# A change to a kernel

A Trainium2 kernel in raw Bass. Each change is traced through the code before it is run; then its result is given, and at the end why.

## The inputs

From the reference program:

~~~python
D_MODEL = 1024
BATCH = 1
SEQ = 512
DEPTH = 1
DEC_BATCH = 1
DEC_SEQ = 32
PAST_LEN = 256
CHUNK = 64
Q_BLOCK = 128
HEAD_DIM = 64
N_HEADS_A = 8
N_HEADS_B = 8
WIDTH_A = N_HEADS_A * HEAD_DIM
WIDTH_B = N_HEADS_B * HEAD_DIM
IDX_HEADS = 8
IDX_DIM = 64
TOPK_MAX = 256
ROPE_THETA = 500000.0
EPS = 1e-6
NEG_INF = -1e30
D_IN = 4 * WIDTH_A + IDX_HEADS * IDX_DIM + IDX_DIM + IDX_HEADS + 4 * WIDTH_B + 2 * D_MODEL
kernel_name = "dsa_stickbreaking_gated_hybrid_step"
_drawn_inputs = setup_inputs
def setup_inputs(seed: int = 0) -> dict:
    key = jax.random.key(seed)
    ks = jax.random.split(key, 16)
    nrm = lambda k, shape, scale: jax.random.normal(k, shape, jnp.float32) * scale
    return {
        "x_prompt": nrm(ks[0], (BATCH, SEQ, D_MODEL), 1.0),
        "x_sample": nrm(ks[1], (DEC_BATCH, DEC_SEQ, D_MODEL), 1.0),
        "cache_a_k": nrm(ks[2], (DEPTH, DEC_BATCH, PAST_LEN, N_HEADS_A, HEAD_DIM), 1.0),
        "cache_a_v": nrm(ks[3], (DEPTH, DEC_BATCH, PAST_LEN, N_HEADS_A, HEAD_DIM), 1.0),
        "cache_idx_k": nrm(ks[4], (DEPTH, DEC_BATCH, PAST_LEN, IDX_DIM), 1.0),
        "cache_b_k": nrm(ks[5], (DEPTH, DEC_BATCH, PAST_LEN, N_HEADS_B, HEAD_DIM), 1.0),
        "cache_b_v": nrm(ks[6], (DEPTH, DEC_BATCH, PAST_LEN, N_HEADS_B, HEAD_DIM), 1.0),
        "norm_g": 1.0 + nrm(ks[7], (DEPTH, D_MODEL), 0.02),
        "w_in": nrm(ks[8], (DEPTH, D_MODEL, D_IN), D_MODEL ** -0.5),
        "q_norm_g": 1.0 + nrm(ks[9], (DEPTH, HEAD_DIM), 0.02),
        "k_norm_g": 1.0 + nrm(ks[10], (DEPTH, HEAD_DIM), 0.02),
        "idx_k_norm_g": 1.0 + nrm(ks[11], (DEPTH, IDX_DIM), 0.02),
        "w_a_out": nrm(ks[12], (DEPTH, WIDTH_A, D_MODEL), WIDTH_A ** -0.5),
        "w_b_out": nrm(ks[13], (DEPTH, WIDTH_B, D_MODEL), WIDTH_B ** -0.5),
        "w_o": nrm(ks[14], (DEPTH, D_MODEL, D_MODEL), D_MODEL ** -0.5),
    }
def setup_inputs(seed=0):
    import zlib
    import numpy as np
    out = dict(_drawn_inputs(seed))
    spreads = {}
    factors = {'cache_b_k': 3.033, 'norm_g': 2.844, 'q_norm_g': 8.0, 'idx_k_norm_g': 2.759}
    for name, (base, spread) in spreads.items():
        noise = np.random.default_rng([zlib.crc32(name.encode()), seed]).standard_normal(out[name].shape)
        drawn = base * np.exp(spread * noise) if base else spread * noise
        out[name] = __import__('jax').numpy.asarray(drawn.astype(out[name].dtype))
    for name, factor in factors.items():
        out[name] = (out[name] * factor).astype(out[name].dtype)
    return out
~~~

## The kernel

This version passes the check below. Parts that the changes do not touch are left out, as marked.

~~~python
from contextlib import ExitStack
import numpy as np
import concourse.bass as bass
from concourse import mybir
F32 = mybir.dt.float32
F32R = mybir.dt.float32r
BF16 = mybir.dt.bfloat16
ALU = mybir.AluOpType
ACT = mybir.ActivationFunctionType
AX = mybir.AxisListType
P = 128
D = 1024
KC = D // P
SEQ, DEC, PAST = 512, 32, 256
NT = SEQ + DEC
HALF_NT = NT // 2
H, HD = 8, 64
PAIRS = H // 2
W = H * HD
# ... lines 20 to 24 left out
KEYS = SEQ + SKEYS
EPS = 1e-6
NEG = -1e30
TAKEN = -3e38
ROT = HD // 4
HR = ROT // 2
UC = 256
TILES = [(0, P), (P, P), (2 * P, P), (3 * P, P), (SEQ, DEC)]
QA, KA, VA, UA, QI = (W * i for i in range(5))
KI = QI + W
# ... lines 35 to 39 left out
KW = HD + H
FIRST = KW + W
FIRST_AT = NT + 1
# ... lines 43 to 45 left out
KIND = {"vb": "tm", "ka": "tm", "qa": "tm", "va": "tm", "kb": "fm", "qb": "fm", "ub": "fm", "ua": "fm"}
COL = {"vb": VB, "kb": KB, "qb": QB, "ka": KA, "qa": QA, "va": VA, "ua": UA, "ub": UB}
UNITS = [(n, KIND[n[:2]]) for n in ("vb0", "vb1", "ka0", "ka1", "kb0", "kb1", "qb0", "qb1", "ub0", "qa0", "qa1", "ub1",
                                    "ua0", "ua1", "va0", "va1")]
N_PROJ = len(UNITS)
EARLY_GATES = 2
# ... lines 52 to 54 left out
FAST = [f"gate{d}" for d in range(3, D // P)]
# ... lines 56 to 58 left out
U = {name: i for i, (name, _) in enumerate(UNITS)}
GROUPS = []
# ... lines 61 to 105 left out
    elif _g in PRE_B:
        BANK.append((6, 7, 2, 3)[PRE_B.index(_g) % 4])
    elif _g in B_FILL:
        BANK.append((7, 2, 3)[B_FILL.index(_g) % 3])
    elif _g in POST_B:
        BANK.append((7, 6)[POST_B.index(_g) % 2])
    elif _g in A_FILL:
# ... lines 113 to 118 left out
    return sum(1 for k in range(g + 1) if ON_ACT[k] == act)
# ... lines 120 to 124 left out
def unit_cols(u):
    return 2 * EC * P if UNITS[u][1] == "mix" else KC * UC
# ... lines 127 to 133 stand in the diff
    return sum(UNITS[v][1] == "tm" for v in range(U[name] + 1))
def big_index(u):
    return sum(kind != "mix" for _, kind in UNITS[:u])
ITEMS = ([("iq", p) for p in range(PAIRS)] + [("ik", 0), ("is", 0)]
# ... lines 138 to 144 left out
SUM_FIRST = 6
DOTS = [(h, b) for b in SCORED[:3] for h in range(H)] + [(0, "s"), (4, "s")]
# ... lines 147 to 153 stand in the diff
QUARTER = KC * UC // 4
SLOT = 7 * QUARTER
PRODUCTS = [("p1", "b11", "x11", "a"), ("p5", "t1", "s1", "b"), ("p6", "t2", "s2", "a"), ("p3", "b22", "s4", "b"),
# ... lines 157 to 162 stand in the diff
def build(nc, x_kw_qi, cache_a_k, cache_a_v, cache_idx_k, cache_b_k, cache_b_v, q_norm_g, k_norm_g,
          idx_k_norm_g, rope_const, w_units, w_mixes,
          y_fm, new_a_k_p, new_a_v_p, new_idx_k_p, new_b_k_fm, new_b_v_p,
          new_a_k_s, new_a_v_s, new_idx_k_s, new_b_v_s):
    with ExitStack() as ctx:
        place = [(nc.sbuf_base + 63) // 64 * 64]
        def sb_at(name, cols, dt, at):
            return nc.alloc_sbuf_tensor_at(name, [P, cols], dt, offset=at)
        def sb(name, cols, dt=F32):
            at = place[0]
            place[0] += (4 * cols + 31) // 32 * 32
            return sb_at(name, cols, dt, at)
        def sem(name):
            return ctx.enter_context(nc.semaphore(name))
# ... lines 177 to 182 stand in the diff
        whi = by(2, sb("whi", 2 * KC * UC, F32R)[:, :])
        wlo = by(2, sb("wlo", 2 * KC * UC, F32R)[:, :])
        at_v = place[0]
        vals = by(7, sb("vals", 7 * W)[:, :])
        at_q = place[0]
# ... lines 188 to 191 left out
        at_tm = place[0]
# ... lines 193 to 197 left out
        at_wk = place[0]
# ... lines 199 to 254 left out
        v_flat = sb_at("gates_v", 7 * W, F32, at_v)[:, :]
        gates = ([by(2, wk_flat[:, c:c + 2 * NT]) for c in (4096, 4096 + 2 * NT, 0, 2 * NT, 4 * NT)]
                 + [by(2, v_flat[:, c:c + 2 * NT]) for c in (0, 2 * NT, 4 * NT)])
        ohi_a = by(PAIRS, sb_at("ohi_a", PAIRS * NT, F32R, at_tm)[:, :])
# ... lines 259 to 265 stand in the diff
            s_hi[n] = by(KC // 2, sb_at(f"{n}_hi", half_x, F32R, at_tm + 8 * k * half_x)[:, :])
            s_lo[n] = by(KC // 2, sb_at(f"{n}_lo", half_x, F32R, at_tm + 8 * k * half_x + 4 * half_x)[:, :])
        s_sum = {n: by(KC // 2, v) for n, v in (("s1", wk_flat[:, 4096:4096 + half_x]),
                                                ("s2", wk_flat[:, 4096 + half_x:4096 + 2 * half_x]),
                                                ("s4", q_flat[:, PAIRS * NT:PAIRS * NT + half_x]),
                                                ("s3", q_flat[:, PAIRS * NT + half_x:PAIRS * NT + 2 * half_x]))}
        assert at_tm + 24 * half_x <= at_wk
        for n, c, h in (("x11", 0, 0), ("x12", 4, 0), ("s3", 0, 1), ("x22", 4, 1)):
# ... lines 274 to 279 stand in the diff
        assert at_q + 8 * SLOT <= at_tm and at_whi + 8 * SLOT <= at_v
        PS = ctx.enter_context(nc.psum_tensor("PS", [P, 8 * 512], F32))
        ps = by(8, PS[:, :])
        flat = PS[:, :]
# ... lines 284 to 292 stand in the diff
        f_hi0, chunk_done, xs_scaled, xn_hi, xn_lo = (
            sem(n) for n in ("f_hi0", "chunk_done", "xs_scaled", "xn_hi", "xn_lo"))
        kw_done, kw_raw_out, qi_done, qi_out, qi_rows = (
            sem(n) for n in ("kw_done", "kw_raw_out", "qi_done", "qi_out", "qi_rows"))
        r_wide_ready, rb_done, rb_out = (sem(n) for n in ("r_wide_ready", "rb_done", "rb_out"))
        sample_rows, group_done, group_act, group_dve = (
            sem(n) for n in ("sample_rows", "group_done", "group_act", "group_dve"))
        kw_tr, kw_out, ki_ss, ki_rs, i_rows = (sem(n) for n in ("kw_tr", "kw_out", "ki_ss", "ki_rs", "i_rows"))
        item_done, item_hi, item_lo, item_out = (sem(n) for n in ("item_done", "item_hi", "item_lo", "item_out"))
        dot_done, relu_done, acc_done = (sem(n) for n in ("dot_done", "relu_done", "acc_done"))
        topk_step, bias_done, bias_rep = (sem(n) for n in ("topk_step", "bias_done", "bias_rep"))
        k_rows, q_rows = sem("k_rows"), sem("q_rows")
        squared, summed_up, rooted, neg_done = (sem(n) for n in ("squared", "summed_up", "rooted", "neg_done"))
        z_begun, z_done, sig_done, scan_done, a_done, at_done, at_out, pv_done, pv_out = (
            sem(n) for n in ("z_begun", "z_done", "sig_done", "scan_done", "a_done", "at_done", "at_out", "pv_done", "pv_out"))
        lg_done, mx_done, e_done, p_done, pt_done, pt_out, av_done, av_out = (
            sem(n) for n in ("lg_done", "mx_done", "e_done", "p_done", "pt_done", "pt_out", "av_done", "av_out"))
        u_sig, o_hi, o_lo, q_turned = (sem(n) for n in ("u_sig", "o_hi", "o_lo", "q_turned"))
        gates_done, gates_sig, mix_done, mix_used, mixed, m_hi, m_lo = (
            sem(n) for n in ("gates_done", "gates_sig", "mix_done", "mix_used", "mixed", "m_hi", "m_lo"))
        s_summed, s_high, s_low, s3_moved, s3_high, s3_low = (
# ... lines 314 to 324 stand in the diff
        def rows_s(ap):
            return ap.rearrange("a b s h d -> (a b s) (h d)") if len(ap.shape) == 5 else ap.rearrange("a b s d -> (a b s) d")
        def halved(h):
            return slice(HALF_NT * h, HALF_NT * (h + 1))
# ... lines 329 to 338 left out
        def gates_counted(d, f):
            return 2 * (d - EARLY_GATES) + f + 1
        block = ctx.enter_context(nc.Block())
        @block.sync
        def _(sp):
            def load_unit(name):
                uu = U[name]
                if uu >= 2 and UNITS[uu - 2][1] == "fast":
                    sp.wait_ge(f_lo_done, len(PARTS) * (fast_index(uu - 2) + 1))
# ... lines 348 to 354 stand in the diff
                if c >= 2:
                    sp.wait_ge(x_in[max(c - 3, 0)], 16)
                sp.dma_start(stage(c), x_kw_qi[c]).then_inc(x_in[c], 16)
            load_unit("vb0")
            sp.dma_start(rope, rope_const).then_inc(const_in, 16)
            sp.dma_start(gk[:, 0, :], q_norm_g).then_inc(const_in, 16)
            sp.dma_start(gk[:, 1, :], k_norm_g).then_inc(const_in, 16)
            sp.dma_start(gk[:, 2, :], idx_k_norm_g).then_inc(const_in, 16)
            load_unit("vb1")
            sp.dma_start(past_i, cache_idx_k).then_inc(cache_i_in, 16)
# ... lines 365 to 367 left out
            sp.dma_start(vals[:, 4:6, :], rows_p(cache_b_v)).then_inc(cache_bv_in, 16)
# ... lines 369 to 394 left out
            sp.dma_start(kT[:, :, SEQ:SEQ + PAST], cache_a_k).then_inc(cache_ak_in, 16)
            load_unit("gate0")
            sp.wait_ge(pv_done, N_STEPS)
            sp.dma_start(vals[:, 4:6, :], rows_p(cache_a_v)).then_inc(cache_av_in, 16)
            load_unit("gate1")
            sp.wait_ge(sample_rows, sample_units("va1"))
            group_out_wait(sp, LAST_GROUP[U["va1"]])
            sp.dma_start(rows_p(new_a_v_p), vals[:, 0:4, :]).then_inc(st_va, 16)
            sp.dma_start(rows_s(new_a_v_s), vals[0:DEC, 6, :]).then_inc(st_va, 16)
# ... lines 404 to 418 stand in the diff
                sp.wait_ge(s, 32)
        @block.tensor
        def _(pe):
            PASSES = ((0, 0), (0, 1), (1, 0))
            xpart, wpart, fpart = (xhi, xlo), (whi, wlo), (fhi, flo)
# ... lines 424 to 444 left out
            for b in range(2):
                mm = pe.matmul(ps[0:2 * DEC, 4, :], xst[:, 0, :], fpart[b][:, 0, KW:FIRST], start=(b == 0), stop=False)
            mm.then_inc(chunk_done, 1)
            for c in range(1, KC):
                pe.wait_ge(x_lo, c + 1)
                pe.wait_ge(f_lo, c + 1)
                for h in range(2):
                    for k, (a, b) in enumerate(PASSES):
                        mm = pe.matmul(ps[0:KW, 6 + h, 0:HALF_NT], fpart[b][:, c, 0:KW], xpart[a][:, c, halved(h)],
# ... lines 454 to 469 left out
                for t, (t0, n) in enumerate(TILES[0:4]):
                    for k, (a, b) in enumerate(PASSES):
                        mm = pe.matmul(ps[:, t, :], xpart[a][:, c, t0:t0 + n], fpart[b][:, c, KW:FIRST],
# ... lines 473 to 480 left out
                for b in range(2):
                    mm = pe.matmul(ps[0:2 * DEC, 4, :], xst[:, c, :], fpart[b][:, c, KW:FIRST],
# ... lines 483 to 744 left out
            def fast_gate(i):
                banks = FAST_BANKS[i % 2]
                for n, form, block_, b in PRODUCTS:
                    part = [form in p for p in PARTS].index(True)
# ... lines 749 to 776 left out
                    opens = n in ("p1", "p5", "p2")
                    for c in range(KC // 2):
                        for k, (a, w) in enumerate(PASSES):
                            mm = pe.matmul(ps[:, banks[b], 0:HALF_NT], weights_of(i, form, w)[:, c, :],
# ... lines 781 to 785 left out
            mpart = (mhi, mlo)
            def o_of(part, br, c):
                return olo[:, PAIRS * br + c, :] if part else (ohi_b if br else ohi_a)[:, c, :]
            def mix(d):
                uu = U[f"mix{d}"]
                pe.wait_ge(w_lo, direct_index(uu) + 1)
                if d == 0:
                    pe.wait_ge(f_dve, 3 * len(FAST))
                elif d == 1:
                    pe.wait_ge(f_act, 4 * len(FAST))
                else:
                    pe.wait_ge(mix_used, d - 1)
                for br in (1, 0):
                    for h in range(2):
                        k = 0
                        for c in range(EC):
                            if d == 0 and h == 0:
                                pe.wait_ge(o_lo, PAIRS * (1 - br) + c + 1)
                            for a, b in PASSES:
                                mm = pe.matmul(ps[:, MIX_BANK[d] + 2 * br + h, 0:HALF_NT],
# ... lines 806 to 837 stand in the diff
            def link(ins):
                chain[0] += 1
                ins.then_inc(act_chain, 1)
                act.wait_ge(act_chain, chain[0])
            def w_high(name):
                uu = U[name]
                act.wait_ge(raw_ready[uu % 2], raw_count(uu))
                if uu >= 2:
                    v = uu - 2
                    kind, d = UNITS[v][1], UNITS[v][0][3:]
                    if v < GROUPED:
                        act.wait_ge(group_done, LAST_GROUP[v] + 1)
# ... lines 850 to 860 stand in the diff
            for c in range(KC):
                if c == 0:
                    act.wait_ge(x0_in, 16)
                    act.activation(xhi[:, 0, halved(0)], x_of(0)[:, halved(0)], ACT.Copy, scale=gain_of(0)).then_inc(x_hi0, 1)
# ... lines 865 to 868 left out
                if c == 0:
                    act.activation(xhi[:, 0, halved(1)], x_of(0)[:, halved(1)], ACT.Copy, scale=gain_of(0)).then_inc(x_hi, 1)
# ... lines 871 to 913 left out
            def evacuate(g):
                uu, part = GROUPS[g]
# ... lines 916 to 1129 left out
            def fast_high(i, part):
# ... lines 1131 to 1141 left out
                first = PARTS[part][0]
                o, n = QUARTER * FORMS[first], QUARTER * len(PARTS[part])
                if first in QUAD:
                    src = raw[:, uu % 2, QUARTER * QUAD[first]:QUARTER * QUAD[first] + n]
                else:
                    act.wait_ge(t_done, 3 * i + (1 if first == "t1" else 3))
                    src = slots_t[i % 2][:, o:o + n]
# ... lines 1149 to 1169 left out
            for i in range(len(FAST)):
# ... lines 1171 to 1182 left out
                taken(i, "p4", 0, 1)
                if i < EARLY_GATES:
                    group_out_wait(act, LAST_GROUP[U[f"gate{i}"]])
                    act.activation(gates[i], gates[i], ACT.Sigmoid).then_inc(gates_sig, 2)
                act.wait_ge(f_dve, 3 * i + 3)
# ... lines 1188 to 1199 stand in the diff
            def link(ins):
                chain[0] += 1
                ins.then_inc(dve_chain, 1)
                dve.wait_ge(dve_chain, chain[0])
            def w_low(name):
# ... lines 1205 to 1211 stand in the diff
                    dve.wait_ge(f_in, 16)
                    dve.tensor_copy(fhi[:, 0, :], first_of(0)).then_inc(f_hi0, 1)
                    dve.wait_ge(x_hi0, 1)
                dve.wait_ge(x_hi, c + 1)
                dve.scalar_tensor_tensor(xlo[:, c, :], x_of(c), gain_of(c), xhi[:, c, :].bitcast(F32),
                                         ALU.mult, ALU.subtract).then_inc(x_lo, 1)
# ... lines 1218 to 1221 left out
                dve.tensor_tensor(flo[:, c, :], first_of(c), fhi[:, c, :].bitcast(F32), ALU.subtract).then_inc(f_lo, 1)
# ... lines 1223 to 1561 left out
                dve.tensor_copy(s3_sum, s_sum["s3"]).then_inc(s3_moved, 1)
# ... lines 1563 to 1573 left out
                dve.tensor_tensor(t["t2"], q[QUAD["b22"]], t["t1"], ALU.subtract).then_inc(t_done, 1)
                dve.wait_ge(t_done, 2)
                dve.tensor_tensor(t["t4"], q[QUAD["b21"]], t["t2"], ALU.subtract).then_inc(t_done, 1)
# ... lines 1577 to 1602 left out
            def fast_low(i, part):
# ... lines 1604 to 1606 left out
                uu, first = U[FAST[i]], PARTS[part][0]
                o, n = QUARTER * FORMS[first], QUARTER * len(PARTS[part])
                lo, hi = slots_lo[i % 2][:, o:o + n], slots_hi[i % 2][:, o:o + n].bitcast(F32)
                if first in QUAD:
                    src = raw[:, uu % 2, QUARTER * QUAD[first]:QUARTER * QUAD[first] + n]
                else:
                    src = slots_t[i % 2][:, o:o + n]
# ... lines 1614 to 1620 left out
            dve.tensor_tensor(s_lo["s3"], s3_sum, s_hi["s3"].bitcast(F32), ALU.subtract).then_inc(s3_low, 1)
# ... lines 1622 to 1632 left out
            def weight_sums(i):
# ... lines 1634 to 1642 left out
                both = slots_t[i % 2][:, QUARTER * FORMS["t1"]:QUARTER * (FORMS["t1"] + 2)]
# ... lines 1644 to 1646 left out
                dve.tensor_tensor(t["t2"], q[QUAD["b22"]], t["t1"], ALU.subtract).then_inc(t_done, 1)
                dve.wait_ge(t_done, 3 * i + 2)
                dve.tensor_tensor(t["t4"], q[QUAD["b21"]], t["t2"], ALU.subtract).then_inc(t_done, 1)
            for i in range(len(FAST)):
# ... lines 1651 to 1654 left out
                added(i, "p3", 3, 1, 0)
                next_low(i, 2)
                added(i, "p7", 2, 1, 1)
                if i >= 1:
                    o_low(i - 1)
                next_low(i, 3)
# ... lines 1661 to 1689 stand in the diff
            def link(ins):
                chain[0] += 1
                ins.then_inc(pool_chain, 1)
                pool.wait_ge(pool_chain, chain[0])
# ... lines 1694 to 1757 left out
            for t in range(N_STEPS + 2):
# ... lines 1759 to 1761 left out
                for k in range(2):
                    filled(mine[k])
                    if Q_SQUARE + 2 <= 2 * t + k < Q_SQUARE + 7:
# ... lines 1765 to 1770 stand in the diff
         (1, 1, SEQ, H, HD), (1, 1, SEQ, H, HD), (1, 1, SEQ, HD), (P, PAIRS, NT), (1, 1, SEQ, H, HD),
         (1, 1, DEC, H, HD), (1, 1, DEC, H, HD), (1, 1, DEC, HD), (1, 1, DEC, H, HD)]
def rope_tables():
    half = HR
    freq = np.float32(500000.0) ** (-np.arange(half, dtype=np.float32) / np.float32(half))
    pos = np.zeros((5, P), np.float32)
# ... lines 1777 to 1782 left out
def by_partition(w):
    rows, cols = w.shape
    return w.reshape(rows // P, P, cols).transpose(1, 0, 2)
def laid_out(inputs):
    w_in, w_a, w_b, w_o = (np.asarray(inputs[n])[0] for n in ("w_in", "w_a_out", "w_b_out", "w_o"))
    tokens = np.concatenate([np.asarray(inputs["x_prompt"])[0], np.asarray(inputs["x_sample"])[0]], axis=0)
    gains = np.asarray(inputs["norm_g"]).reshape(D, 1)
    first = np.concatenate([gains, tokens.T, w_in[:, KI:KI + KW], w_in[:, QI:QI + W]], axis=1)
    units = []
    for name, kind in UNITS:
        if kind in ("tm", "fm"):
            c = COL[name[:2]] + UC * int(name[2])
            units.append(by_partition(w_in[:, c:c + UC]))
        elif kind == "fast":
            c = P * int(name[4:])
            a, b = (by_partition(w_in[:, k + c:k + c + P]) for k in (GA, GB))
            units.append(np.concatenate([a[:, 0:4], b[:, 0:4], b[:, 4:8], a[:, 4:8]], axis=1).reshape(P, KC, UC))
        elif kind == "gate":
            c = P * int(name[4:])
# ... lines 1802 to 1808 stand in the diff
    index_keys = np.asarray(inputs["cache_idx_k"])[0, 0].T
    mixes = [by_partition(np.concatenate([w[:, P * d:P * d + P] for w in (w_a, w_b)], axis=0)) for d in range(D // P)]
    return {"x_kw_qi": first.reshape(KC, P, CHUNK_COLS), "w_units": np.stack(units).reshape(len(units), P, KC * UC),
            "w_mixes": np.stack(mixes).reshape(D // P, P, 2 * EC * P), "rope_const": rope_tables(),
            "cache_a_k": keys("cache_a_k"), "cache_b_k": keys("cache_b_k"),
            "cache_idx_k": np.concatenate([index_keys, index_keys], axis=0)}
def kernel(**inputs):
# ... lines 1816 to 1820 left out
    for name in _INS:
# ... lines 1822 to 1828 left out
        args.append(nc.dram_tensor(f"in_{name}", a.shape, mybir.dt.from_np(a.dtype), kind="ExternalInput").ap())
    for i, shape in enumerate(_OUTS):
        args.append(nc.dram_tensor(f"out_{i}", shape, F32, kind="ExternalOutput").ap())
# ... lines 1832 to 1836 left out
    _, a_k, a_v, i_k, _, b_v, a_k_s, a_v_s, i_k_s, b_v_s = outs
# ... lines 1838 to 1840 left out
~~~

## The check

Each version is built for the chip and then run in the instruction-level simulator with its race detector on. The run must end, and the outputs must be finite and agree with the reference within bounds. A version can fail by a data race, a semaphore race, a deadlock, NaN or inf, wrong values, a read of memory that it has not written, or a refusal by the build. The simulator fills memory that was never written with NaN and refuses most reads of bytes that still belong to an earlier tile.

## Change 1, to the kernel above

~~~diff
--- before.py
+++ after.py
@@ -127,7 +127,7 @@
 def raw_count(u):
     return 16 * (u // 2 + 1)
 def direct_index(u):
-    return sum(kind != "fast" for _, kind in UNITS[:u])
+    return sum(kind not in ("fast", "out") for _, kind in UNITS[:u])
 def fast_index(u):
     return sum(kind == "fast" for _, kind in UNITS[:u])
 def sample_units(name):
@@ -147,7 +147,6 @@
 DOT_BANKS = 4
 ROUNDS = {3: TOPK_P // 8, 2: TOPK_P // 8, 1: TOPK_P // 8, "s": TOPK_S // 8}
 MIX_BANK = [4, 0, 4, 0, 4, 0, 4, 0]
-OUT_BANK = [4, 5, 6, 7, 0, 1, 2, 3]
 FORMS = {"b11": 0, "t1": 1, "t3": 2, "t2": 3, "t4": 4, "b22": 5, "b21": 6}
 QUAD = {"b11": 0, "b12": 1, "b22": 2, "b21": 3}
 PARTS = [("b11",), ("t1", "t3"), ("t2", "t4"), ("b22", "b21")]
@@ -157,6 +156,27 @@
             ("p7", "t3", "s3", "a"), ("p2", "b21", "x12", "c"), ("p4", "t4", "x22", "a")]
 AT = {n: k + 1 for k, (n, _, _, _) in enumerate(PRODUCTS)}
 SUM_STEPS = (0, 1, 3)
+OUTS = D // UC
+K_HALVES = ((0, 1, 4, 5), (2, 3, 6, 7))
+M_FORMS = ("s1", "s2", "s4", "s3")
+LAST_SUMS = {"s3": 1, "s1": 2, "s2": 3, "s4": 4}
+FIRST_OUT = [("p1", "b11", "x11", "a"), ("p2", "b21", "x12", "c"), ("p4", "t4", "x22", "d"), ("p5", "t1", "s1", "b"),
+             ("p6", "t2", "s2", "a"), ("p3", "b22", "s4", "b"), ("p7", "t3", "s3", "a")]
+OUT_BANKS = [{"a": 4, "b": 5, "c": 6, "d": 7}, {"a": 0, "b": 1, "c": 2}]
+FIRST_TAKEN = [("p1", 0, 0), ("p2", 0, 0), ("p4", 0, 1), ("p5", 1, 1), ("p6", 1, 0), ("p3", 1, 0), ("p7", 0, 1), ("p7", 1, 1)]
+LATER_TAKEN = [("p1", 0, 0), ("p5", 1, 1), ("p6", 1, 0), ("p3", 1, 0), ("p7", 1, 1), ("p2", 0, 0), ("p4", 0, 1)]
+def out_products(o):
+    return PRODUCTS if o else FIRST_OUT
+def out_taken(o):
+    return LATER_TAKEN if o else FIRST_TAKEN
+def taken_by(o, k):
+    return (len(FIRST_TAKEN) + len(LATER_TAKEN) * (o - 1) if o else 0) + k + 1
+def product_at(o, product):
+    return len(PRODUCTS) * o + [n for n, _, _, _ in out_products(o)].index(product) + 1
+def taken_last(o, product):
+    return taken_by(o, max(k for k, (n, _, _) in enumerate(out_taken(o)) if n == product))
+def m_form(pair, form):
+    return len(M_FORMS) * pair + M_FORMS.index(form) + 1
 FAST_BANKS = [{"a": 0, "b": 2, "c": 4}, {"a": 1, "b": 3, "c": 5}]
 def n_keys(b):
     return SKEYS if b == "s" else P * (b + 1)
@@ -177,6 +197,7 @@
         def by(c, ap):
             return ap.rearrange("p (c n) -> p c n", c=c)
         xhi = by(KC, sb("xhi", KC * NT, F32R)[:, :])
+        at_xlo = place[0]
         xlo = by(KC, sb("xlo", KC * NT, F32R)[:, :])
         raw = by(2, sb("raw", 2 * KC * UC)[:, :])
         at_whi = place[0]
@@ -259,7 +280,7 @@
         ohi_b = by(PAIRS, sb_at("ohi_b", PAIRS * NT, F32R, at_bias)[:, :])
         olo = by(2 * PAIRS, sb_at("olo", 2 * PAIRS * NT, F32R, at_o)[:, :])
         mhi, mlo = xhi, xlo
-        res = by(KC, sb_at("res", KC * NT, F32, at_q)[:, :])
+        res = [gates[d] for d in (0, 1, 4, 5)]
         half_x = KC // 2 * HALF_NT
         s_hi, s_lo = {}, {}
         for k, n in enumerate(("s1", "s2", "s4")):
@@ -274,6 +295,13 @@
             s_hi[n] = xhi[:, c:c + KC // 2, HALF_NT * h:HALF_NT * (h + 1)]
             s_lo[n] = xlo[:, c:c + KC // 2, HALF_NT * h:HALF_NT * (h + 1)]
         s3_sum = by(KC // 2, bias[:, 0:half_x])
+        s1_at = [at_wk + 4 * NT, at_wk + 12 * NT, at_v + 12 * NT, at_v + 20 * NT]
+        s1_hi = [sb_at(f"ms1_hi{k}", HALF_NT, F32R, at)[:, :] for k, at in enumerate(s1_at)]
+        s1_lo = [sb_at(f"ms1_lo{k}", HALF_NT, F32R, at + 4 * HALF_NT)[:, :] for k, at in enumerate(s1_at)]
+        s1_sum = [sb_at(f"ms1_sum{k}", HALF_NT, F32, at + 4 * HALF_NT)[:, :] for k, at in enumerate(s1_at)]
+        x_sum_place = by(KC, sb_at("ms3_sum", KC * NT, F32, at_xlo)[:, :])
+        s_raw = {n: by(KC // 2, sb_at(f"m{n}_sum", half_x, F32, at_tm + 8 * k * half_x + 4 * half_x)[:, :])
+                 for k, n in ((1, "s2"), (2, "s4"))}
         slots_hi = [sb_at(f"slot_hi{k}", SLOT, F32R, at)[:, :] for k, at in enumerate((at_q, at_whi))]
         slots_lo = [sb_at(f"slot_lo{k}", SLOT, F32R, at + 4 * SLOT)[:, :] for k, at in enumerate((at_q, at_whi))]
         slots_t = [sb_at(f"slot_t{k}", SLOT, F32, at + 4 * SLOT)[:, :] for k, at in enumerate((at_q, at_whi))]
@@ -284,9 +312,9 @@
         x_in = [sem(f"x_in{c}") for c in range(KC)]
         f_in, x0_in, x_hi0 = sem("f_in"), sem("x0_in"), sem("x_hi0")
         raw_ready = [sem("raw_ready0"), sem("raw_ready1")]
-        const_in, cache_i_in, cache_bk_in, cache_bv_in, cache_ak_in, cache_av_in, res_in = (
-            sem(n) for n in ("const_in", "cache_i_in", "cache_bk_in", "cache_bv_in", "cache_ak_in", "cache_av_in",
-                             "res_in"))
+        const_in, cache_i_in, cache_bk_in, cache_bv_in, cache_ak_in, cache_av_in = (
+            sem(n) for n in ("const_in", "cache_i_in", "cache_bk_in", "cache_bv_in", "cache_ak_in", "cache_av_in"))
+        out_res = [sem(f"out_res{o}") for o in range(OUTS)]
         w_hi, w_lo, const_ready = (sem(n) for n in ("w_hi", "w_lo", "const_ready"))
         x_sq, x_added, x_ss, x_mean, x_rs = (sem(n) for n in ("x_sq", "x_added", "x_ss", "x_mean", "x_rs"))
         x_hi, x_lo, f_hi, f_lo, x_st = (sem(n) for n in ("x_hi", "x_lo", "f_hi", "f_lo", "x_st"))
@@ -314,11 +342,36 @@
             sem(n) for n in ("s_summed", "s_high", "s_low", "s3_moved", "s3_high", "s3_low"))
         t_done, f_hi_done, f_lo_done, f_done, f_act, f_dve, f_sig = (
             sem(n) for n in ("t_done", "f_hi_done", "f_lo_done", "f_done", "f_act", "f_dve", "f_sig"))
-        y_done, y_out = sem("y_done"), sem("y_out")
+        out_raw = [sem("out_raw0"), sem("out_raw1")]
+        yt_done, y_hi_done, y_lo_first, y_lo_done, y_done, y_added = (
+            sem(n) for n in ("yt_done", "y_hi_done", "y_lo_first", "y_lo_done", "y_done", "y_added"))
+        ms_summed, ms_last, ms_high, ms_low = (sem(n) for n in ("ms_summed", "ms_last", "ms_high", "ms_low"))
         st_ki, st_kb, st_vb, st_ka, st_va, st_y = (sem(n) for n in ("st_ki", "st_kb", "st_vb", "st_ka", "st_va", "st_y"))
         act_chain, dve_chain, pool_chain = sem("act_chain"), sem("dve_chain"), sem("pool_chain")
         def wview(buf, uu):
             return by(2 * EC if UNITS[uu][1] == "mix" else KC, buf[:, uu % 2, 0:unit_cols(uu)])
+        def raw_of(uu):
+            n, d = unit_cols(uu), UNITS[uu][0][3:]
+            if UNITS[uu][1] == "mix":
+                return raw[:, 0, n * (int(d) % 2):n * (int(d) % 2 + 1)]
+            if UNITS[uu][1] == "out":
+                return raw[:, 1 - int(d) % 2, :]
+            return raw[:, uu % 2, 0:n]
+        def m_block(part, block_, k):
+            if block_ == "s1":
+                return (s1_hi, s1_lo)[part][k]
+            if block_ in ("s2", "s4"):
+                return (s_hi, s_lo)[part][block_][:, k, :]
+            half, h = {"x11": (0, 0), "x12": (1, 0), "x22": (1, 1), "s3": (0, 1)}[block_]
+            return (mhi, mlo)[part][:, K_HALVES[half][k], halved(h)]
+        def m_sum(form, k):
+            if form == "s1":
+                return s1_sum[k]
+            if form == "s3":
+                return x_sum_place[:, K_HALVES[0][k], halved(1)]
+            return s_raw[form][:, k, :]
+        def m_raw(half, k, h):
+            return gates[K_HALVES[half][k]][:, 0, halved(h)]
         def rows_p(ap):
             ap = ap.rearrange("a b s h d -> (a b s) (h d)") if len(ap.shape) == 5 else ap.rearrange("a b s d -> (a b s) d")
             return ap.rearrange("(t p) n -> p t n", p=P)
@@ -348,7 +401,26 @@
                 elif uu >= 2:
                     sp.wait_ge(w_lo, direct_index(uu - 2) + 1)
                 src = w_mixes[int(name[3:])] if UNITS[uu][1] == "mix" else w_units[big_index(uu)]
-                sp.dma_start(raw[:, uu % 2, 0:unit_cols(uu)], src).then_inc(raw_ready[uu % 2], 16)
+                sp.dma_start(raw_of(uu), src).then_inc(raw_ready[uu % 2], 16)
+            def load_out(o):
+                uu = U[f"out{o}"]
+                if o == 0:
+                    sp.wait_ge(f_lo_done, len(PARTS) * len(FAST))
+                elif o == 1:
+                    sp.wait_ge(w_lo, direct_index(U["mix7"]) + 1)
+                elif o == 2:
+                    sp.wait_ge(y_lo_first, len(PARTS))
+                else:
+                    sp.wait_ge(y_lo_done, len(PARTS) * (o - 2))
+                sp.dma_start(raw_of(uu), w_units[big_index(uu)]).then_inc(out_raw[o % 2], 16)
+            def load_res(o):
+                if o < 3:
+                    sp.wait_ge(ms_summed, o + 1)
+                else:
+                    sp.wait_ge(ms_last, len(M_FORMS))
+                sp.wait_ge(m_lo, (1, 2, 5, 6)[o])
+                e = UC // P * o
+                sp.dma_start(res[o], x_kw_qi.rearrange("c p n -> p c n")[:, e:e + UC // P, 1:FIRST_AT]).then_inc(out_res[o], 16)
             sp.dma_start(stage(0)[:, 0:1 + HALF_NT], x_kw_qi[0][:, 0:1 + HALF_NT]).then_inc(x0_in, 16)
             sp.dma_start(stage(0)[:, 1 + HALF_NT:FIRST_AT], x_kw_qi[0][:, 1 + HALF_NT:FIRST_AT]).then_inc(x_in[0], 16)
             for c in range(1, KC):
@@ -404,15 +476,23 @@
             sp.wait_ge(bias_done, 1)
             for r in range(4):
                 sp.dma_start(bias_r[32 * r:32 * r + 32, :], bias_s[0:DEC, :]).then_inc(bias_rep, 16)
-            for name, _ in UNITS[U["gate2"]:]:
+            for name, _ in UNITS[U["gate2"]:U["mix2"]]:
                 load_unit(name)
-                if name == "mix2":
-                    sp.wait_ge(f_done, len(PRODUCTS) * len(FAST))
-                    sp.dma_start(res, x_kw_qi.rearrange("c p n -> p c n")[:, :, 1:FIRST_AT]).then_inc(res_in, 16)
-            for g in range(2 * KC):
-                e, h = divmod(g, 2)
-                sp.wait_ge(y_out, g + 1)
-                sp.dma_start(y_fm[:, e, halved(h)], res[:, e, halved(h)]).then_inc(st_y, 16)
+            load_out(0)
+            for name, _ in UNITS[U["mix2"]:U["out0"]]:
+                load_unit(name)
+            load_res(0)
+            load_res(1)
+            load_out(2)
+            load_out(1)
+            load_res(2)
+            load_res(3)
+            load_out(3)
+            for o in range(OUTS):
+                seen = {(f, h): k for k, (_, f, h) in enumerate(out_taken(o))}
+                for (f, h), k in sorted(seen.items(), key=lambda v: v[1]):
+                    sp.wait_ge(y_added, taken_by(o, k))
+                    sp.dma_start(y_fm[:, UC // P * o + f, halved(h)], res[o][:, f, halved(h)]).then_inc(st_y, 16)
             sp.wait_ge(st_y, 16 * 2 * KC)
             sp.wait_ge(st_kb, 16)
             for s in (st_ki, st_vb, st_ka, st_va):
@@ -806,32 +886,53 @@
                                                wview(wpart[b], uu)[:, EC * br + c, :],
                                                o_of(a, br, c)[:, halved(h)], start=(k == 0), stop=(k == 11))
                                 k += 1
-                mm.then_inc(mix_done, 1)
+                        if br == 0 or h == 1:
+                            mm.then_inc(mix_done, 1)
             for d in range(D // P):
                 mix(d)
-            def out_group(g, chunks):
-                e, h = divmod(g, 2)
-                uu = U[f"out{e // 2}"]
-                for c in chunks:
-                    for a, b in PASSES:
-                        mm = pe.matmul(ps[:, OUT_BANK[g % 8], 0:HALF_NT], wview(wpart[b], uu)[:, c, P * (e % 2):P * (e % 2) + P],
-                                       mpart[a][:, c, halved(h)], start=(c + a + b == 0), stop=(c == KC - 1 and a == 1))
-                return mm
-            pe.wait_ge(mix_used, D // P - 1)
-            pe.wait_ge(m_lo, D // P - 1)
-            pe.wait_ge(w_lo, direct_index(U["out0"]) + 1)
-            for g in range(3):
-                out_group(g, range(KC - 1))
-            pe.wait_ge(m_lo, D // P)
-            for g in range(3):
-                out_group(g, [KC - 1]).then_inc(y_done, 1)
-            pe.wait_ge(mix_used, D // P)
-            for g in range(3, 2 * KC):
-                if g % 4 == 0:
-                    pe.wait_ge(w_lo, direct_index(U[f"out{g // 4}"]) + 1)
-                if g >= 8:
-                    pe.wait_ge(y_out, g - 7)
-                out_group(g, range(KC)).then_inc(y_done, 1)
+            def out(o):
+                banks = OUT_BANKS[o % 2]
+                for n, form, block_, b in out_products(o):
+                    part = [form in p for p in PARTS].index(True)
+                    if o == 0:
+                        pe.wait_ge(y_lo_first, (0, 2, 3, 1)[part] + 1)
+                    else:
+                        pe.wait_ge(y_lo_done, len(PARTS) * (o - 1) + (0, 2, 3, 1)[part] + 1)
+                    if n == "p1":
+                        if o >= 2:
+                            pe.wait_ge(y_added, taken_by(o - 1, -1))
+                        else:
+                            pe.wait_ge(mix_used, D // P - 1 + o)
+                    elif n in ("p5", "p2") and o >= 2:
+                        pe.wait_ge(y_added, taken_last(o - 2, "p3" if n == "p5" else "p2"))
+                    elif n == "p6":
+                        pe.wait_ge(y_added, taken_last(o, "p1"))
+                    elif n == "p3":
+                        pe.wait_ge(y_added, taken_last(o, "p5"))
+                    elif n == "p7":
+                        pe.wait_ge(y_added, taken_last(o, "p6"))
+                    elif n == "p4" and o >= 1:
+                        pe.wait_ge(y_added, taken_last(o, "p7"))
+                    opens = n in ("p1", "p5", "p2") or b == "d"
+                    for c in range(KC // 2):
+                        if o == 0:
+                            if n == "p1" and c == 0:
+                                pe.wait_ge(m_lo, D // P - 1)
+                            elif n == "p2" and c == KC // 2 - 1:
+                                pe.wait_ge(m_lo, D // P)
+                            elif n == "p4" and c == KC // 2 - 1:
+                                pe.wait_ge(m_lo, D // P + 1)
+                            elif block_ in M_FORMS:
+                                pe.wait_ge(ms_low, m_form(c, block_))
+                        for k, (a, w) in enumerate(PASSES):
+                            q = QUARTER * FORMS[form]
+                            wt = by(KC // 2, (slots_hi, slots_lo)[w][o % 2][:, q:q + QUARTER])
+                            mm = pe.matmul(ps[:, banks[b], 0:HALF_NT], wt[:, c, :], m_block(a, block_, c),
+                                           start=(opens and c + k == 0), stop=(c == KC // 2 - 1 and k == 2),
+                                           skip_group_check=True)
+                    mm.then_inc(y_done, 1)
+            for o in range(OUTS):
+                out(o)
         @block.scalar
         def _(act):
             chain = [0]
@@ -850,11 +951,9 @@
                     elif kind == "fast":
                         act.wait_ge(f_done, len(PRODUCTS) * (len(FAST) - 1))
                     elif kind == "mix":
-                        act.wait_ge(mix_done, int(d) + 1)
-                    else:
-                        act.wait_ge(y_done, 4 * (int(d) + 1))
+                        act.wait_ge(mix_done, 3 * (int(d) + 1))
                 n = unit_cols(uu)
-                act.activation(whi[:, uu % 2, 0:n], raw[:, uu % 2, 0:n], ACT.Copy).then_inc(w_hi, 1)
+                act.activation(whi[:, uu % 2, 0:n], raw_of(uu), ACT.Copy).then_inc(w_hi, 1)
             act.dma_start(first_of(0), x_kw_qi[0][:, FIRST_AT:CHUNK_COLS]).then_inc(f_in, 16)
             act.wait_ge(const_ready, 2)
             act.activation(mx[:, 0:2], unity, ACT.Square)
@@ -1188,12 +1287,53 @@
                 act.wait_ge(f_act, 4 * i + 4)
                 g = gates[EARLY_GATES + 1 + i]
                 act.activation(g, g, ACT.Sigmoid).then_inc(f_sig, 1)
+            def out_high(o, part):
+                uu = U[f"out{o}"]
+                first = PARTS[part][0]
+                q, n = QUARTER * FORMS[first], QUARTER * len(PARTS[part])
+                if part == 0:
+                    act.wait_ge(out_raw[o % 2], 16 * (o // 2 + 1))
+                    if o == 0:
+                        act.wait_ge(f_done, len(PRODUCTS) * len(FAST))
+                    elif o == 1:
+                        act.wait_ge(mix_done, 3 * D // P)
+                    else:
+                        act.wait_ge(y_done, len(PRODUCTS) * (o - 1))
+                if first in QUAD:
+                    src = raw_of(uu)[:, QUARTER * QUAD[first]:QUARTER * QUAD[first] + n]
+                else:
+                    act.wait_ge(yt_done, 3 * o + (1 if first == "t1" else 3))
+                    src = slots_t[o % 2][:, q:q + n]
+                act.activation(slots_hi[o % 2][:, q:q + n], src, ACT.Copy).then_inc(y_hi_done, 1)
+            def sum_high_m(pair):
+                for form in M_FORMS:
+                    if pair < 3:
+                        act.wait_ge(ms_summed, pair + 1)
+                    else:
+                        act.wait_ge(ms_last, LAST_SUMS[form])
+                    act.activation(m_block(0, form, pair), m_sum(form, pair), ACT.Copy).then_inc(ms_high, 1)
             for d in range(D // P):
+                if d == D // P - 1:
+                    for h in range(2):
+                        act.wait_ge(mixed, d + 1 + h)
+                        act.activation(mhi[:, d, halved(h)], gates[d][:, 0, halved(h)], ACT.Copy).then_inc(m_hi, 1)
+                        if h == 0:
+                            sum_high_m(2)
+                    sum_high_m(3)
+                    break
                 act.wait_ge(mixed, d + 1)
-                act.activation(mhi[:, d, :], gates[d][:, 0, :], ACT.Copy).then_inc(m_hi, 1)
-                w_high(f"mix{d + 2}" if d + 2 < D // P else f"out{d + 2 - D // P}")
-            for o in range(2, D // UC):
-                w_high(f"out{o}")
+                n = HALF_NT if d in K_HALVES[0] else NT
+                act.activation(mhi[:, d, 0:n], gates[d][:, 0, 0:n], ACT.Copy).then_inc(m_hi, 1)
+                if d + 2 < D // P:
+                    w_high(f"mix{d + 2}")
+                if d in (1, 2):
+                    for part in ((0, 3), (1, 2))[d - 1]:
+                        out_high(0, part)
+                elif d in (4, 5):
+                    sum_high_m(d - 4)
+            for o in range(1, OUTS):
+                for part in (0, 3, 1, 2):
+                    out_high(o, part)
         @block.vector
         def _(dve):
             chain = [0]
@@ -1205,7 +1345,7 @@
                 uu = U[name]
                 dve.wait_ge(w_hi, direct_index(uu) + 1)
                 n = unit_cols(uu)
-                dve.tensor_tensor(wlo[:, uu % 2, 0:n], raw[:, uu % 2, 0:n], whi[:, uu % 2, 0:n].bitcast(F32),
+                dve.tensor_tensor(wlo[:, uu % 2, 0:n], raw_of(uu), whi[:, uu % 2, 0:n].bitcast(F32),
                                   ALU.subtract).then_inc(w_lo, 1)
             def x_low(c):
                 if c == 0:
@@ -1661,29 +1801,126 @@
                 added(i, "p2", 1, 0, 0)
             for c in range(PAIRS, 2 * PAIRS):
                 o_low(c)
-            for d in range(D // P):
-                dve.wait_ge(mix_done, d + 1)
+            def sum_low_m(pair, form):
+                dve.wait_ge(ms_high, m_form(pair, form))
+                dve.tensor_tensor(m_block(1, form, pair), m_sum(form, pair), m_block(0, form, pair).bitcast(F32),
+                                  ALU.subtract).then_inc(ms_low, 1)
+            def sum_m(form):
+                k = KC // 2 - 1
+                a, b, op = {"s3": (m_raw(0, k, 0), m_raw(0, k, 1), ALU.subtract),
+                            "s1": (m_raw(0, k, 1), m_raw(1, k, 1), ALU.add),
+                            "s2": (m_sum("s1", k), m_raw(0, k, 0), ALU.subtract),
+                            "s4": (m_raw(1, k, 0), m_sum("s2", k), ALU.subtract)}[form]
+                if form != "s3":
+                    dve.wait_ge(ms_last, LAST_SUMS[form] - 1)
+                dve.tensor_tensor(m_sum(form, k), a, b, op).then_inc(ms_last, 1)
+            def m_low(d, lo, hi, count):
+                dve.wait_ge(m_hi, count)
+                dve.tensor_tensor(mlo[:, d, lo:hi], gates[d][:, 0, lo:hi], mhi[:, d, lo:hi].bitcast(F32),
+                                  ALU.subtract).then_inc(m_lo, 1)
+            def gated(d, f, h):
+                g = gates[d][:, f, :]
+                bank = MIX_BANK[d] + 2 * f
+                if h is None:
+                    v, z = by(2, g), ps[:, bank:bank + 2, 0:HALF_NT]
+                else:
+                    v, z = g[:, halved(h)], ps[:, bank + h, 0:HALF_NT]
+                return dve.tensor_tensor(v, v, z, ALU.mult)
+            for d in range(D // P - 1):
+                dve.wait_ge(mix_done, 3 * d + 1)
                 if d <= EARLY_GATES:
                     dve.wait_ge(gates_sig, 2 * (EARLY_GATES + 1))
                 else:
                     dve.wait_ge(f_sig, d - EARLY_GATES)
-                for f in range(2):
-                    v = by(2, gates[d][:, f, :])
-                    last = dve.tensor_tensor(v, v, ps[:, MIX_BANK[d] + 2 * f:MIX_BANK[d] + 2 * f + 2, 0:HALF_NT], ALU.mult)
-                last.then_inc(mix_used, 1)
+                gated(d, 1, None)
+                dve.wait_ge(mix_done, 3 * d + 3)
+                gated(d, 0, None).then_inc(mix_used, 1)
                 dve.wait_ge(mix_used, d + 1)
                 dve.tensor_tensor(gates[d][:, 0, :], gates[d][:, 0, :], gates[d][:, 1, :], ALU.add).then_inc(mixed, 1)
-                dve.wait_ge(m_hi, d + 1)
-                dve.tensor_tensor(mlo[:, d, :], gates[d][:, 0, :], mhi[:, d, :].bitcast(F32), ALU.subtract).then_inc(m_lo, 1)
-                w_low(f"mix{d + 2}" if d + 2 < D // P else f"out{d + 2 - D // P}")
-            dve.wait_ge(res_in, 16)
-            for g in range(2 * KC):
-                e, h = divmod(g, 2)
-                dve.wait_ge(y_done, g + 1)
-                v = res[:, e, halved(h)]
-                dve.tensor_tensor(v, v, ps[:, OUT_BANK[g % 8], 0:HALF_NT], ALU.add).then_inc(y_out, 1)
-                if g % 4 == 3 and g // 4 + 2 < D // UC:
-                    w_low(f"out{g // 4 + 2}")
+                m_low(d, 0, HALF_NT if d in K_HALVES[0] else NT, d + 1)
+                if d + 2 < D // P:
+                    w_low(f"mix{d + 2}")
+                if d in (4, 5):
+                    for form in M_FORMS:
+                        sum_low_m(d - 4, form)
+            d = D // P - 1
+            dve.wait_ge(mix_done, 3 * d + 1)
+            dve.wait_ge(f_sig, d - EARLY_GATES)
+            link(gated(d, 1, None))
+            dve.wait_ge(mixed, d)
+            sum_m("s3")
+            for h in range(2):
+                dve.wait_ge(mix_done, 3 * d + 2 + h)
+                ins = gated(d, 0, h)
+                if h == 0:
+                    link(ins)
+                else:
+                    ins.then_inc(mix_used, 1)
+                    dve.wait_ge(mix_used, d + 1)
+                dve.tensor_tensor(gates[d][:, 0, halved(h)], gates[d][:, 0, halved(h)], gates[d][:, 1, halved(h)],
+                                  ALU.add).then_inc(mixed, 1)
+                if h == 0:
+                    m_low(d, 0, HALF_NT, d + 1)
+            dve.wait_ge(mixed, d + 2)
+            for form in ("s1", "s2", "s4"):
+                sum_m(form)
+            m_low(d, HALF_NT, NT, d + 2)
+            for form in M_FORMS:
+                sum_low_m(2, form)
+            def out_added(o, k):
+                n, f, h = out_taken(o)[k]
+                dve.wait_ge(y_done, product_at(o, n))
+                if k == 0:
+                    dve.wait_ge(out_res[o], 16)
+                before = [j for j in range(k) if out_taken(o)[j][1:] == (f, h)]
+                if before:
+                    dve.wait_ge(y_added, taken_by(o, before[-1]))
+                bank = OUT_BANKS[o % 2][[b for m, _, _, b in out_products(o) if m == n][0]]
+                v = res[o][:, f, halved(h)]
+                dve.tensor_tensor(v, v, ps[:, bank, 0:HALF_NT], ALU.add).then_inc(y_added, 1)
+            def out_low(o, j):
+                if o >= OUTS:
+                    return
+                part = (0, 3, 1, 2)[j]
+                dve.wait_ge(y_hi_done, len(PARTS) * o + j + 1)
+                uu, first = U[f"out{o}"], PARTS[part][0]
+                q, n = QUARTER * FORMS[first], QUARTER * len(PARTS[part])
+                if part == 1:
+                    dve.wait_ge(yt_done, 3 * o + 2)
+                if first in QUAD:
+                    src = raw_of(uu)[:, QUARTER * QUAD[first]:QUARTER * QUAD[first] + n]
+                else:
+                    src = slots_t[o % 2][:, q:q + n]
+                dve.tensor_tensor(slots_lo[o % 2][:, q:q + n], src, slots_hi[o % 2][:, q:q + n].bitcast(F32),
+                                  ALU.subtract).then_inc(y_lo_done, 1)
+            sum_low_m(3, "s1")
+            out_added(0, 0)
+            sum_low_m(3, "s2")
+            out_added(0, 1)
+            sum_low_m(3, "s4")
+            sum_low_m(3, "s3")
+            out_added(0, 2)
+            out_low(1, 0)
+            out_added(0, 3)
+            out_low(1, 1)
+            out_added(0, 4)
+            out_low(1, 2)
+            out_added(0, 5)
+            out_low(1, 3)
+            out_added(0, 6)
+            out_added(0, 7)
+            for o in range(1, OUTS):
+                out_added(o, 0)
+                out_low(o + 1, 0)
+                out_added(o, 1)
+                out_low(o + 1, 1)
+                out_added(o, 2)
+                out_added(o, 3)
+                out_low(o + 1, 2)
+                out_added(o, 4)
+                out_low(o + 1, 3)
+                out_added(o, 5)
+                out_added(o, 6)
         @block.gpsimd
         def _(pool):
             chain = [0]
@@ -1765,6 +2002,48 @@
                         roots(2 * t + k - Q_SQUARE + 3)
             for g in POST_B + A_FILL[:5]:
                 filled(g)
+            def out_sums(o):
+                uu = U[f"out{o}"]
+                pool.wait_ge(out_raw[o % 2], 16 * (o // 2 + 1))
+                if o == 0:
+                    pool.wait_ge(f_done, len(PRODUCTS) * len(FAST))
+                elif o == 1:
+                    pool.wait_ge(mix_done, 3 * D // P)
+                else:
+                    pool.wait_ge(y_done, len(PRODUCTS) * (o - 1))
+                q = [raw_of(uu)[:, QUARTER * k:QUARTER * (k + 1)] for k in range(4)]
+                t = {n: slots_t[o % 2][:, QUARTER * FORMS[n]:QUARTER * (FORMS[n] + 1)] for n in ("t1", "t2", "t4")}
+                both = slots_t[o % 2][:, QUARTER * FORMS["t1"]:QUARTER * (FORMS["t1"] + 2)]
+                pool.tensor_tensor(both, raw_of(uu)[:, QUARTER:3 * QUARTER], raw_of(uu)[:, 0:2 * QUARTER],
+                                   ALU.subtract).then_inc(yt_done, 1)
+                pool.wait_ge(yt_done, 3 * o + 1)
+                pool.tensor_tensor(t["t2"], q[QUAD["b22"]], t["t1"], ALU.subtract).then_inc(yt_done, 1)
+                pool.wait_ge(yt_done, 3 * o + 2)
+                pool.tensor_tensor(t["t4"], q[QUAD["b21"]], t["t2"], ALU.subtract).then_inc(yt_done, 1)
+            def first_low(j):
+                part = (0, 3, 1, 2)[j]
+                pool.wait_ge(y_hi_done, j + 1)
+                first = PARTS[part][0]
+                q, n = QUARTER * FORMS[first], QUARTER * len(PARTS[part])
+                if first in QUAD:
+                    src = raw_of(U["out0"])[:, QUARTER * QUAD[first]:QUARTER * QUAD[first] + n]
+                else:
+                    src = slots_t[0][:, q:q + n]
+                pool.tensor_tensor(slots_lo[0][:, q:q + n], src, slots_hi[0][:, q:q + n].bitcast(F32),
+                                   ALU.subtract).then_inc(y_lo_first, 1)
+            def pair_sums(k):
+                pool.wait_ge(mixed, K_HALVES[1][k] + 1)
+                link(pool.tensor_tensor(m_sum("s1", k), m_raw(0, k, 1), m_raw(1, k, 1), ALU.add))
+                link(pool.tensor_tensor(m_sum("s2", k), m_sum("s1", k), m_raw(0, k, 0), ALU.subtract))
+                pool.tensor_tensor(m_sum("s4", k), m_raw(1, k, 0), m_sum("s2", k), ALU.subtract)
+                pool.tensor_tensor(m_sum("s3", k), m_raw(0, k, 0), m_raw(0, k, 1), ALU.subtract).then_inc(ms_summed, 1)
+            out_sums(0)
+            for j in range(len(PARTS)):
+                first_low(j)
+            for k in range(KC // 2 - 1):
+                pair_sums(k)
+            for o in range(1, OUTS):
+                out_sums(o)
 _INS = ["x_kw_qi", "cache_a_k", "cache_a_v", "cache_idx_k", "cache_b_k", "cache_b_v", "q_norm_g", "k_norm_g",
         "idx_k_norm_g", "rope_const", "w_units", "w_mixes"]
 _OUTS = [(P, KC, NT),
@@ -1802,7 +2081,9 @@
             units.append(by_partition(np.concatenate([w_in[:, GA + c:GA + c + P], w_in[:, GB + c:GB + c + P]], axis=1)))
         elif kind == "out":
             c = UC * int(name[3:])
-            units.append(by_partition(w_o[:, c:c + UC]))
+            a, b = (by_partition(w_o[:, k:k + P]) for k in (c, c + P))
+            low, high = (list(k) for k in K_HALVES)
+            units.append(np.concatenate([a[:, low], b[:, low], b[:, high], a[:, high]], axis=1).reshape(P, KC, UC))
     def keys(name):
         rows = np.asarray(inputs[name])[0, 0]
         return rows.reshape(PAST, PAIRS, 2, HD).transpose(2, 3, 1, 0).reshape(P, PAIRS, PAST)
~~~

### Trace

**1. Hunks in order.**
- `direct_index` drops "out" units. `OUT_BANK` goes. Product, bank and taken tables arrive for a seven-product scheme.
- `at_xlo` is recorded. `res` becomes `gates[0,1,4,5]`. Places for s1, s2, s3, s4 of the mixed data are laid over gates, xlo and the tm region.
- Semaphores: `out_res[4]`, `out_raw[2]`, `yt_done`, `y_hi_done`, `y_lo_first`, `y_lo_done`, `y_added`, `ms_*`.
- `raw_of` moves mixes into raw slot 0 (halves), out0/out2 into slot 1, out1/out3 into slot 0.
- SP: new loads and stores. PE: `mix_done` three times per mix, new `out(o)`. ACT: `out_high`, `sum_high_m`. DVE: split gating, sums, lows, adds. Pool: `out_sums`, `first_low`, `pair_sums`.
- Host: w_o packed as four quadrants.

**2. Is the algebra right?** With A = m transposed: s1 = A21+A22, s2 = s1-A11, s3 = A11-A21, s4 = A12-s2, matching `pair_sums` and `sum_m`. Quadrants are b11 = a[low], b12 = b[low], b22 = b[high], b21 = a[high]. The two-quarter subtraction gives t1 = b12-b11 and t3 = b22-b12; then t2 = b22-t1 and t4 = b21-t2. Later outs: (0,0) = p1+p2; (1,0) = (p1+p6)+(p5+p3); (1,1) = p5+(p1+p6+p7); (0,1) = p1+p6+p7+p4, with t4 carrying the minus sign. For out0, p4 sits alone in bank d, and p7's bank is added to both (0,1) and (1,1). Both agree with the identity.

**3. Do raw slots collide?** One slot is 2048 elements and a mix has 1024. Taking the units as 16 projections, 8 gates and 8 mixes, mix0 is unit 24 and waits `f_lo_done` 16 (gate6, slot 0). mix1 waits 20 and takes the second half of slot 0. out0 waits 20, freeing gate7's slot 1. mix2 waits mix0's `w_lo`. out1 waits mix7's `w_lo`, which also covers mix6. out2 waits `y_lo_first` 4, which covers the last reader of out0's raw data. out3 waits `y_lo_done` 4. `out_raw[0]` reaches 16 then 32, its second load following the first's readers, so each wait has one meaning.

**4. Split-weight slots.** SLOT is 3584. Slot 0 at `at_q` was last used by fast 4; ACT and Pool wait `f_done` 35. Slot 1 overlays whi/wlo; both wait `mix_done` 3*1024//128 = 24, which is the total. For o=2,3 they wait `y_done` 7 and 14. `slots_t` shares bytes with `slots_lo`: the t1 low could overwrite t1 before t2 is formed. `out_low` part 1 waits `yt_done` 3*o+2, and `first_low` follows a Pool wait on 2. The t2/t4 low follows a high that waited 3*o+3. No early overwrite remains.

**5. Mix counters and banks.** Per mix, increments come after br1/h1, br0/h0 and br0/h1: 3d+1, 3d+2, 3d+3. DVE reads banks +2,+3 at 3d+1 while PE writes +0,+1, which are other banks. At d=7, 23 permits bank 0 while PE is in bank 1. `w_high` waits 3*(d+1), the whole mix. The f=1 product has no increment, but a later DVE product has; ScalarE/VectorE queues are strict FIFO by the Trainium skill's PSUM page, and the add waits for that later completion. At d=7 the f=1 product is linked.

**6. Do the aliases overwrite live data?** Gate d takes 8*NT bytes, f=1 at +4*NT. `s1_at` names f=1 of gates 2, 3, 6, 7: wk+4NT, wk+12NT, v+12NT, v+20NT. hi plus lo is 4*NT bytes, an exact fit; the last ends at 24*544 = 13056 of 14336. Pool waits `mixed` 3, 4, 7, so those f=1 parts are dead. Pair 3's s1, s2 and s4 wait `mixed` 9. s3 lands in xlo chunks 0,1,4,5, second half; `m_low` for those chunks writes only the first half, and ACT's `m_hi` copies write only `0:HALF_NT` of mhi. Old xlo readers ended with `f_done` 35. s2/s4 use at_tm+8704 onward, past `ohi_a`'s 8704 bytes. `at_o` lies in left-out lines, so its distance from these areas is not visible.

**7. Residual over gates.** `load_res(0)` waits `ms_summed` 1 and `m_lo` 1; (1) waits 2,2; (2) waits 3,5; (3) waits `ms_last` 4 and `m_lo` 6. gates[5] is read by s3, s1 and s2, all at or before `ms_last` 3. ACT's reads precede each `m_lo`. Shapes are [P,2,NT] on both sides.

**8. Sum handshakes.** `ms_high` and `ms_low` follow s1,s2,s4,s3 for pairs 0 to 3; `m_form(3,"s3")` = 16. `LAST_SUMS` agrees with the issue order s3,s1,s2,s4. Pool links s1 and s2 before reading them. Could s4 be unfinished when s3 increments `ms_summed`? The GPSIMD queue is FIFO per Q7 and completion takes all cores, so s3's completion covers s4 on each core. Elementwise ops keep each core on its own partitions.

**9. First out on PE.** p1 takes bank 4 after `mix_used` 7 (mix6 read) and `m_lo` 7. p2 c=3 waits 8 and p4 c=3 waits 9: chunk 7 h0 and h1 respectively. p5, p6, p3, p7 wait per-chunk `ms_low`. p6 reuses bank 4 after `y_added` 1, p3 bank 5 after 4, p7 bank 4 after 5. Only p1, p5, p2 and bank d open with start, each alone in its bank, so has_written stays set for p6, p7 and p3.

**10. Later outs.** out1 waits `mix_used` 8 for banks 0..2. out2's p1 waits `taken_by(1,-1)` = 8, all of out0. out3's waits 15. p4 waits p7's addition. The weight map `(0,2,3,1)[part]` inverts order 0,3,1,2.

**11. Can it cycle?** At d=4 DVE waits `ms_high`, ACT waits `ms_summed` 1, Pool needs `y_hi_done` 4, which ACT issued at d=1,2, and `mixed` 3, reached at d=2. At d=7 ACT gives `m_hi` 8 before waiting for `mixed` 9, and DVE needs only 8 to go on. pair_sums(2) needs `mixed` 7, already there. DVE issues all pair-3 lows before waiting on p5. `out_low(1,0)` needs SP's `load_out(1)`, behind `load_out(2)`, which needs only `y_lo_first` 4. `out_low(3,*)` needs `load_out(3)`, behind `load_res(3)` and `y_lo_done` 4; both precede it on DVE. `y_done` 14 is reached before DVE finishes out1's last add. No cycle.

**12. Stores.** Each out yields four (f,h) entries at their last addition; 16 stores match `16 * 2 * KC`. Repeated additions to one (f,h) wait for the preceding one.

**13. Operand legality.** Pool operands are all SBUF. The F32R low written by Pool is a new producer; the Trainium skill does not say whether that form is restricted. DVE takes one PSUM input per op. `skip_group_check` covers reopened groups. New offsets are multiples of 32 bytes from their bases.

**14. Weighing.** No fault follows from the printed lines. The riskiest new access is the residual DMA over gates[0,1,4,5], closed by `sp.wait_ge(m_lo, (1, 2, 5, 6)[o])` with the sum waits. The remaining doubts are the hidden `at_o` and Pool writing F32R. The forecast is a pass.

Verdict before the run: it passes the check (chance of passing: 79 in 100).

### Result

The version passed the check. It also gave the right result on a Trainium2 chip.

## Why change 1 passed

A near version failed with a semaphore race:

~~~text
SemaphoreRace: SP (I-225) increments semaphore 112:raw_ready1 from 192 to 208 and is not ordered after DVE (I-6616)'s wait for it >= 192, which can be met by SP (I-221) (incremented it to 192) and also by this update: on hardware the wait may pass after either.
~~~

From that version to this one:

~~~diff
--- before.py
+++ after.py
@@ -313,7 +313,7 @@
         f_in, x0_in, x_hi0 = sem("f_in"), sem("x0_in"), sem("x_hi0")
         raw_ready = [sem("raw_ready0"), sem("raw_ready1")]
-        const_in, cache_i_in, cache_bk_in, cache_bv_in, cache_ak_in, cache_av_in, res_in = (
-            sem(n) for n in ("const_in", "cache_i_in", "cache_bk_in", "cache_bv_in", "cache_ak_in", "cache_av_in",
-                             "res_in"))
+        const_in, cache_i_in, cache_bk_in, cache_bv_in, cache_ak_in, cache_av_in = (
+            sem(n) for n in ("const_in", "cache_i_in", "cache_bk_in", "cache_bv_in", "cache_ak_in", "cache_av_in"))
+        out_res = [sem(f"out_res{o}") for o in range(OUTS)]
         w_hi, w_lo, const_ready = (sem(n) for n in ("w_hi", "w_lo", "const_ready"))
         x_sq, x_added, x_ss, x_mean, x_rs = (sem(n) for n in ("x_sq", "x_added", "x_ss", "x_mean", "x_rs"))
@@ -397,7 +397,5 @@
             def load_unit(name):
                 uu = U[name]
-                if name == "mix1":
-                    sp.wait_ge(f_lo_done, len(PARTS) * (len(FAST) - 1))
-                elif uu >= 2 and UNITS[uu - 2][1] == "fast":
+                if uu >= 2 and UNITS[uu - 2][1] == "fast":
                     sp.wait_ge(f_lo_done, len(PARTS) * (fast_index(uu - 2) + 1))
                 elif uu >= 2:
@@ -423,5 +421,5 @@
                 sp.wait_ge(m_lo, (1, 2, 5, 6)[o])
                 e = UC // P * o
-                sp.dma_start(res[o], x_kw_qi.rearrange("c p n -> p c n")[:, e:e + UC // P, 1:FIRST_AT]).then_inc(res_in, 16)
+                sp.dma_start(res[o], x_kw_qi.rearrange("c p n -> p c n")[:, e:e + UC // P, 1:FIRST_AT]).then_inc(out_res[o], 16)
             sp.dma_start(stage(0)[:, 0:1 + HALF_NT], x_kw_qi[0][:, 0:1 + HALF_NT]).then_inc(x0_in, 16)
             sp.dma_start(stage(0)[:, 1 + HALF_NT:FIRST_AT], x_kw_qi[0][:, 1 + HALF_NT:FIRST_AT]).then_inc(x_in[0], 16)
@@ -1874,5 +1872,5 @@
                 dve.wait_ge(y_done, product_at(o, n))
                 if k == 0:
-                    dve.wait_ge(res_in, 16 * (o + 1))
+                    dve.wait_ge(out_res[o], 16)
                 before = [j for j in range(k) if out_taken(o)[j][1:] == (f, h)]
                 if before:
~~~

The easiest place to break was the parity of `raw_ready`. `raw_of` puts mix1 in raw slot 0, but its load still increments `raw_ready[uu % 2]`, and mix1 is unit 25, so it counts on `raw_ready1`. That semaphore is at 192 after gate7 (unit 23, `raw_count` 192), and mix1 raises it to 208.

For memory, mix1 needs only gate6's lows, `f_lo_done` 16. The near version waited exactly that, `len(PARTS) * (len(FAST) - 1)`. So mix1's DMA could increment while DVE's wait for gate7's 192 was still open, and it was not ordered after the increments of gate7's load either. The message names that pair: I-225, likely mix1's load, against I-6616's wait; I-221 is likely gate7's load. This version takes the general branch, `len(PARTS) * (fast_index(uu - 2) + 1)` = 20. The last of those 20 lows is DVE's own work on gate7, so the load follows DVE's wait. The rule, that a DMA's increment which a `wait_ge` for other DMAs' increments did not count must be ordered after that wait or after the increments it counted, fits the message; the DMA page also warns about two in-flight DMAs on one semaphore.

The near version's `res_in` had the same shape: `load_res(0)` and `load_res(1)` could both be in flight while DVE waited for 16. Its run stopped at the other pair, so this is not run. `out_res[o]` gives each load its own semaphore.

The trace in hindsight. Step 3 came nearest: "mix1 waits 20" is the deciding number, but it was used for the raw bytes, where 16 would have been enough. It tested one meaning per wait only for `out_raw`, not for `raw_ready1`, which kept its old parity while the slot moved. Step 7 checked the residual loads' bytes and not their completion semaphores. Step 3 also assumed the left-out unit order; the message's 192 and 208 fit it. Step 6 left `at_o` open, and step 13 left open Pool writing F32R and guessed what `skip_group_check` covers. The simulator pass and the correct chip run settle these for this kernel.

To carry over. When a change moves a DMA's buffer but keeps its semaphore, check separately that the load waits for the new bytes to be free and that its increment follows every open wait on the old count, or the increments that wait counts; give loads that may be in flight together separate semaphores where a wait counts only some of them.
